# A change to a kernel

A Trainium2 kernel in Tile. Each change is traced through the code before it is run; then its result is given, and at the end why.

## The inputs

From the reference program:

~~~python
D_MODEL = 2048
BATCH = 1
SEQ = 512
DEPTH = 1
N_MIXERS = 4
D_FF = 4 * D_MODEL
NORM_EPS = 1e-6
FNET_GROUPS = 8
FNET_GC = D_MODEL // FNET_GROUPS
CONV_WIDTH = 31
GRID_W = 64
NA_HEADS = 16
NA_HEAD_DIM = D_MODEL // NA_HEADS
NA_WIN_H = 8
NA_WIN_W = 16
NA_QCOLS = 16
NA_KBAND = 2 * NA_WIN_W
S5_GC = 16
S5_GROUPS = D_MODEL // S5_GC
S5_STATE = 64
kernel_name = "hybrid_fnet_conformer_natten_s5_encoder"
~~~

## The kernel

This version passes the check below.

~~~python
from contextlib import ExitStack
import numpy as np
import concourse.bass as bass
import concourse.tile as tile
from concourse import mybir
from concourse._compat import with_exitstack
F32 = mybir.dt.float32
F32R = mybir.dt.float32r
AF = mybir.ActivationFunctionType
ALU = mybir.AluOpType
P = 128
S = 512
D = 2048
DFF = 8192
G = 8
GC = D // G
EPS = 1e-6
NP = 258
NQ = 256
NT = P + 2 + P
NF = D // P
NE = 8
ZR = 40
AHEAD = 2
WARM = 10
WL0_AFTER = 11
FOLDS = (4, 5, 6, 7)
LOWS = (9, 9)
START = "zxc"
ADDED = (0, 1, 2)
SUM_AT = 5
HIGH0 = (6, 7)
SPLIT_WX = 11
EARLY = (0, 1)
BEGIN = 2
X_COLS = 3
X_SPLIT = 5
HIGH1 = 2
LOW1 = (3, 3)
PACE = 2
SQ_MID = 12
RAW_V = (0, 2, 4)
ORDERED = (mybir.EngineType.PE, mybir.EngineType.Activation, mybir.EngineType.DVE, mybir.EngineType.Pool)
ORTHO = 1.0 / float(np.sqrt(S * GC))
_A = np.arange(128)
_B = np.r_[128, 255:128:-1]
_GROUPS = np.arange(G)[:, None] * GC
_COLS = (_GROUPS[:, :, None] + np.stack([_A, _B])[None]).ravel()
_HALF = np.arange(128)
_FIRST = np.r_[_HALF, 128, 256 - _HALF[1:]]
_ORDER = np.r_[_FIRST, S - _FIRST[1:], 256]
_C1 = [("cc", P + 1), ("ss", P - 1)]
_C2 = [("tab", 4 * NT), ("zq", 1), ("sx", 1)]
_C3 = [("ex", G * P), ("ones", P)]
def _offsets(parts):
    off, at = {}, 0
    for name, n in parts:
        off[name] = at
        at += n
    return off, at
def _constants():
    c = np.arange(P)
    odd = (c % 2).astype(np.float64)
    cc = np.cos(2 * np.pi * ((c[:, None] * c[None, :]) % GC) / GC)
    cc[0] = 1 - odd
    cc[:, 0] = 1 - odd
    ss = np.sin(2 * np.pi * ((c[:, None] * c[None, :]) % GC) / GC)
    c1 = [cc, odd[:, None], ss[:, 1:]]
    kp = np.r_[_HALF, 128, 0]
    kq = np.r_[128, _HALF[1:]]
    tabs = []
    for t in range(4):
        n = _ORDER.reshape(2, P, 2)[t // 2, :, t % 2, None]
        tabs += [np.cos(2 * np.pi * ((n * kp) % S) / S) * ORTHO, np.sin(2 * np.pi * ((n * kq) % S) / S) * ORTHO]
    zq = np.ones((P, 1))
    zq[0] = 0.0
    sx = np.where((np.arange(P)[:, None] % 16) < G, 1.0, -1.0)
    c2 = [*tabs, zq, sx]
    ex = np.zeros((P, G, P))
    for g in range(G):
        ex[g, g] = odd
        ex[32 + g, g] = odd
    c3 = [ex.reshape(P, G * P), np.ones((P, P))]
    return [np.concatenate(v, 1).astype(np.float32) for v in ([np.eye(P)], c1, c2, c3)]
@with_exitstack
def fnet_mlp_kernel(ctx: ExitStack, tc, xt, xz, g2t, bt, wl, wx, w1, w2, c0, c1, c2, c3, out):
    nc = tc.nc
    small = ctx.enter_context(tc.tile_pool(name="small", bufs=1))
    wraw = ctx.enter_context(tc.tile_pool(name="wraw", bufs=3))
    wspl = ctx.enter_context(tc.tile_pool(name="wspl", bufs=2))
    tmp = ctx.enter_context(tc.tile_pool(name="tmp", bufs=2))
    ps = ctx.enter_context(tc.tile_pool(name="ps", bufs=8, space=bass.MemoryType.PSUM))
    keep = ctx.enter_context(tc.tile_pool(name="keep", bufs=1))
    def f32(t):
        return t.bitcast(F32)
    def bank():
        return ps.tile([P, 512], F32, name="ps")
    def load_w(src):
        raw = wraw.tile([P, D], F32, name="raw", tag="raw")
        nc.sync.dma_start(out=raw, in_=src)
        return raw
    def w_tiles():
        hi = wspl.tile([P, D], F32R, name="w_hi", tag="w_hi")
        lo = wspl.tile([P, D], F32R, name="w_lo", tag="w_lo")
        return hi, lo
    def split_w(raw, hi=None, lo=None):
        if hi is None:
            hi, lo = w_tiles()
        nc.scalar.copy(out=hi, in_=raw)
        nc.vector.tensor_tensor(out=lo, in0=raw, in1=f32(hi), op=ALU.subtract)
        return hi, lo
    def mm3(out_ps, l_hi, l_lo, r_hi, r_lo, start, stop):
        nc.tensor.matmul(out_ps, l_hi, r_hi, start=start, stop=False)
        nc.tensor.matmul(out_ps, l_hi, r_lo, start=False, stop=False)
        nc.tensor.matmul(out_ps, l_lo, r_hi, start=False, stop=stop)
    def rsqrt(v, r, y, t):
        nc.scalar.activation(out=t, in_=v, func=AF.Sqrt)
        nc.vector.reciprocal(out=y, in_=t)
        nc.vector.tensor_tensor(out=t, in0=y, in1=y, op=ALU.mult)
        nc.vector.tensor_tensor(out=t, in0=t, in1=v, op=ALU.mult)
        nc.vector.tensor_scalar(out=t, in0=t, scalar1=-0.5, scalar2=1.5, op0=ALU.mult, op1=ALU.add)
        nc.vector.tensor_tensor(out=r, in0=y, in1=t, op=ALU.mult)
        return r
    def in_program_order(first):
        info = mybir.DependencyInfo(mybir.DependencyClass.NoSync, mybir.DependencyReason.DATA)
        ahead = {}
        for ins in nc.cur_bb.bb.instructions[first:]:
            if ins.engine in ORDERED:
                if ins.engine in ahead:
                    tc.add_manual_dep(ins, ahead[ins.engine], info, reason="program order")
                ahead[ins.engine] = ins.name
    start = len(nc.cur_bb.bb.instructions)
    warm = small.tile([P, 1], F32, name="warm")
    nc.vector.memset(warm, 1.0)
    nc.scalar.activation(out=warm, in_=warm, func=AF.Sqrt)
    idle = small.tile([P, P], F32, name="idle")
    nc.vector.memset(idle, 0.0)
    idle_ps = bank()
    for _ in range(WARM):
        nc.tensor.matmul(idle_ps[:, :P], idle, idle, start=True, stop=True)
    c0_sb = small.tile([P, P + NF], F32, name="c0_sb")
    g2_sb = small.tile([P, NF], F32, name="g2_sb")
    b_sb = small.tile([P, NF], F32, name="b_sb")
    ones_r = small.tile([P, P], F32R, name="ones_r")
    pq = tc.alloc_tile_pool(name="pq", bufs=1, side="right")
    p_hi = [pq.tile([P, NP], F32R, name=f"p_hi{g}") for g in range(G)]
    p_lo = [pq.tile([P, NP], F32R, name=f"p_lo{g}") for g in range(G)]
    q_hi = [pq.tile([P, NQ], F32R, name=f"q_hi{g}") for g in range(G)]
    q_lo = [pq.tile([P, NQ], F32R, name=f"q_lo{g}") for g in range(G)]
    xs = pq.tile([P, NP], F32R, name="xs")
    wxs = pq.tile([P, D], F32R, name="wxs")
    ph = tc.alloc_tile_pool(name="ph", bufs=1, side="right")
    ph2 = tc.alloc_tile_pool(name="ph2", bufs=2, side="right")
    o1, n1 = _offsets(_C1)
    o2, n2 = _offsets(_C2)
    o3, n3 = _offsets(_C3)
    ident, g1_sb = c0_sb[:, :P], c0_sb[:, P:]
    c1_sb = ph.tile([P, n1], F32, name="c1_sb")
    c2_sb = ph.tile([P, n2], F32, name="c2_sb")
    ex_r = ph.tile([P, G * P], F32R, name="ex_r")
    x1 = [keep.tile([P, S], F32, name=f"x1_{f}") for f in range(NF)]
    xz_sb = ph.tile([P, 2 * S + 2], F32, name="xz_sb")
    z8 = ph.tile([P, S], F32R, name="z8")
    wx_raw = ph.tile([P, 256], F32, name="wx_raw")
    wx_hi = ph.tile([P, 256], F32R, name="wx_hi")
    wx_lo = ph.tile([P, 256], F32R, name="wx_lo")
    early_raw = []
    nc.sync.dma_start(out=c0_sb, in_=c0)
    nc.scalar.dma_start(out=x1[1], in_=xt[P:2 * P, :])
    for what in START:
        if what == "x":
            nc.sync.dma_start(out=x1[0], in_=xt[0:P, :])
        elif what == "z":
            nc.scalar.dma_start(out=xz_sb[0:ZR], in_=xz)
        elif what == "c":
            nc.sync.dma_start(out=c1_sb, in_=c1)
    for f in range(2, NF):
        nc.sync.dma_start(out=x1[f], in_=xt[f * P:(f + 1) * P, :])
        if f == WL0_AFTER:
            early_raw.append(load_w(wl[0]))
    nc.vector.memset(f32(ex_r), 0.0)
    nc.vector.memset(f32(z8), 0.0)
    nc.gpsimd.memset(f32(wxs), 0.0)
    nc.gpsimd.dma_start(out=ex_r[0:ZR], in_=c3[0:ZR, o3["ex"]:o3["ex"] + G * P])
    for t in [*p_hi, *p_lo, xs]:
        nc.gpsimd.memset(f32(t)[:, 257:NP], 0.0)
    nc.sync.dma_start(out=c2_sb, in_=c2)
    nc.sync.dma_start(out=wx_raw, in_=wx.rearrange("r (b c) -> (r b) c", b=8))
    early_raw.append(load_w(wl[1]))
    ccx = c1_sb[:, o1["cc"]:o1["cc"] + P + 1]
    ssx = c1_sb[:, o1["ss"]:o1["ss"] + P - 1]
    tab = c2_sb[:, o2["tab"]:o2["tab"] + 4 * NT]
    zq = c2_sb[:, o2["zq"]:o2["zq"] + 1]
    sx = c2_sb[:, o2["sx"]:o2["sx"] + 1]
    def chunk(v, t):
        return v.rearrange("p (h k q) -> p h q k", h=2, q=2)[:, t // 2, t % 2]
    H = D // 2
    raw = ph.tile([P, G, 4, 256], F32, name="raw")
    ms = ph.tile([P, 4, G], F32, name="ms")
    ones = ph.tile([P, 2], F32, name="ones")
    nc.vector.memset(ones, 1.0)
    nc.vector.memset(ms, 0.0)
    quads = [wspl.tile([P, D], F32, name=f"sq{i}", tag=("w_hi", "w_lo")[i]) for i in range(2)]
    added = [quads[i // 4][:, i % 4 * S:(i % 4 + 1) * S] for i in range(8)]
    def add_squares(g):
        if g in ADDED:
            i = 2 * ADDED.index(g)
            for k in (0, 1):
                if i + k:
                    nc.vector.tensor_tensor(out=added[0], in0=added[0], in1=added[i + k], op=ALU.add)
    def square_sums():
        vp = bank()[:, :8]
        for t in range(4):
            nc.tensor.matmul(vp[:, 2 * t:2 * t + 2], chunk(added[0], t), ones, start=True, stop=True)
        nc.vector.tensor_copy(out=ms[:, :, ADDED[0]], in_=vp.rearrange("p (t k) -> p t k", k=2)[:, :, 0])
    def transposes(g):
        if g in ADDED:
            return None
        tp = [bank(), bank()]
        for i in range(2):
            for t in range(4):
                o = (t % 2) * 256 + i * P
                nc.tensor.transpose(out=tp[t // 2][:, o:o + P], in_=chunk(x1[2 * g + i], t), identity=ident)
        return tp
    def squares(g, tp):
        if g in ADDED:
            i = 2 * ADDED.index(g)
            for k in (0, 1):
                nc.scalar.activation(out=added[i + k], in_=x1[2 * g + k], func=AF.Square)
            return
        for t in range(4):
            v = tp[t // 2][:, t % 2 * 256:t % 2 * 256 + 256]
            nc.scalar.activation(out=v, in_=v, func=AF.Square, accum_out=ms[:, t, g:g + 1])
    def fold_channels(g):
        xa, xb = x1[2 * g], x1[2 * g + 1]
        s = ph2.tile([P, S], F32, name="s", tag="s")
        ee = ph2.tile([P, S], F32, name="ee")
        oo = ph2.tile([P, S], F32, name="oo")
        ga = g1_sb[:, 2 * g:2 * g + 1]
        nc.scalar.mul(out=s, in_=xb, mul=g1_sb[:, 2 * g + 1:2 * g + 2])
        nc.vector.scalar_tensor_tensor(out=oo, in0=xa, scalar=ga, in1=s, op0=ALU.mult, op1=ALU.subtract)
        zeros = zero_rows() if g == 0 else iter([])
        next(zeros, None)
        nc.vector.scalar_tensor_tensor(out=ee, in0=xa, scalar=ga, in1=s, op0=ALU.mult, op1=ALU.add)
        next(zeros, None)
        return ee, oo
    def zero_rows():
        z0, z1 = xz_sb[0:ZR, 0:S], xz_sb[0:ZR, S:2 * S]
        nc.scalar.mul(out=z1, in_=z1, mul=xz_sb[0:ZR, 2 * S + 1:2 * S + 2])
        nc.vector.scalar_tensor_tensor(
            out=z0, in0=z0, scalar=xz_sb[0:ZR, 2 * S:2 * S + 1], in1=z1, op0=ALU.mult, op1=ALU.subtract
        )
        yield
        nc.scalar.copy(out=z8[0:ZR], in_=z0)
        nc.vector.tensor_tensor(out=z8[32:ZR], in0=z0[32:ZR], in1=f32(z8)[32:ZR], op=ALU.subtract)
        yield
    def channel_dft(g, ee, oo):
        banks = [bank(), bank()]
        for t in range(4):
            o = (t % 2) * 256 + P + 1
            nc.tensor.matmul(banks[t // 2][:, o:o + P - 1], chunk(oo, t), ssx, start=True, stop=True)
        yield
        for t in range(4):
            o = (t % 2) * 256
            pb = banks[t // 2]
            nc.tensor.matmul(pb[:, o:o + P + 1], chunk(ee, t), ccx, start=True, stop=False)
            nc.tensor.matmul(pb[:, o:o + P], chunk(z8, t), ex_r[:, g * P:(g + 1) * P], start=False, stop=True)
        yield banks
    def keep_raw(g, banks):
        for h in range(2):
            copy = nc.vector.tensor_copy if h == 0 and g in RAW_V else nc.scalar.copy
            copy(out=raw[:, g, 2 * h:2 * h + 2], in_=banks[h].rearrange("p (t k) -> p t k", t=2))
    def split_wx():
        nc.scalar.copy(out=wx_hi, in_=wx_raw)
        nc.vector.tensor_tensor(out=wx_lo, in0=wx_raw, in1=f32(wx_hi), op=ALU.subtract)
        for o, part in ((0, wx_hi), (32, wx_hi), (64, wx_lo)):
            nc.gpsimd.dma_start(out=wxs[o:o + 2 * G].rearrange("r (b c) -> r b c", b=8), in_=part)
    def scale_tables():
        mv = ph.tile([P, 4], F32, name="mv")
        nc.vector.reduce_sum(out=mv, in_=ms, axis=mybir.AxisListType.X)
        nc.vector.tensor_scalar(out=mv, in0=mv, scalar1=1.0 / D, scalar2=EPS, op0=ALU.mult, op1=ALU.add)
        r1 = rsqrt(mv, *(ph.tile([P, 4], F32, name=f"{v}1") for v in ("r", "y", "t")))
        for t in (1, 0, 2, 3):
            ts = tab[:, t * NT:(t + 1) * NT]
            if t % 3:
                nc.vector.tensor_scalar(out=ts, in0=ts, scalar1=r1[:, t:t + 1], scalar2=None, op0=ALU.mult)
            else:
                nc.scalar.mul(out=ts, in_=ts, mul=r1[:, t:t + 1])
    def parity_products(lhs, lo, width):
        bk = bank()
        outs = bk[:, 0:width], bk[:, width:2 * width]
        for odd in (1, 0):
            for t in (odd, 3 - odd):
                nc.tensor.matmul(outs[odd], lhs(t), tab[:, t * NT + lo:t * NT + lo + width], start=t < 2, stop=t >= 2)
        return outs
    def cos_columns(even, odd, tag="ee"):
        full = ph2.tile([P, NP], F32, name="full", tag=tag)
        nc.vector.tensor_tensor(out=full[:, 0:P], in0=even[:, 0:P], in1=odd[:, 0:P], op=ALU.add)
        nc.vector.tensor_tensor(out=full[:, P + 1:256], in0=even[:, 1:P], in1=odd[:, 1:P], op=ALU.subtract)
        nc.vector.tensor_tensor(
            out=full[:, P:257:P], in0=even[:, P:P + 2], in1=odd[:, P:P + 2], op=ALU.subtract
        )
        return full[:, :257]
    def sin_columns(even, odd):
        full = ph2.tile([P, NP], F32, name="full", tag="oo")
        nc.vector.tensor_tensor(out=full[:, 0:P], in0=odd, in1=even, op=ALU.add)
        nc.vector.tensor_tensor(out=full[:, P:256], in0=odd, in1=even, op=ALU.subtract)
        return full[:, :256]
    def odd_columns(odd_ps):
        odd = ph2.tile([P, P + 2], F32, name="odd", tag="odd", bufs=4)[:, :odd_ps.shape[1]]
        nc.scalar.copy(out=odd, in_=odd_ps)
        return odd
    def position_dft(g):
        cp = parity_products(lambda t: raw[:, g, t, 0:P], 0, P + 2)
        sp = parity_products(lambda t: raw[:, g, t, P:], P + 2, P)
        return cp, sp
    def position_columns(cp, sp):
        c_odd, s_odd = odd_columns(cp[1]), odd_columns(sp[1])
        return cos_columns(cp[0], c_odd), sin_columns(sp[0], s_odd)
    def position_split(g, fp, fq):
        nc.scalar.copy(out=p_hi[g][:, :257], in_=fp)
        nc.scalar.mul(out=q_hi[g], in_=fq, mul=zq)
        nc.vector.tensor_tensor(out=p_lo[g][:, :257], in0=fp, in1=f32(p_hi[g])[:, :257], op=ALU.subtract)
        nc.vector.scalar_tensor_tensor(out=q_lo[g], in0=fq, scalar=zq, in1=f32(q_hi[g]), op0=ALU.mult, op1=ALU.subtract)
    def fold_parts(raw_w):
        fw = tmp.tile([P, H], F32, name="fold", tag="tmp")
        nc.vector.tensor_tensor(out=fw, in0=raw_w[:, :H], in1=raw_w[:, H:], op=ALU.add)
        yield
        nc.vector.tensor_tensor(out=raw_w[:, :H], in0=raw_w[:, :H], in1=raw_w[:, H:], op=ALU.subtract)
        yield fw, raw_w[:, :H]
    def fold(f):
        if f < NF:
            return list(fold_parts(load_w(wl[f])))[1]
        raw_w = load_w(w1[f - NF + 2])
        return raw_w[:, :H], raw_w[:, H:]
    def split_high(hi, src, parts=(0, 1)):
        w = src[0].shape[1]
        for i in parts:
            nc.scalar.copy(out=hi[:, i * w:(i + 1) * w], in_=src[i])
    def split_low(src, hi, lo, i):
        w = src[0].shape[1]
        cs = slice(i * w, (i + 1) * w)
        nc.vector.tensor_tensor(out=lo[:, cs], in0=src[i], in1=f32(hi[:, cs]), op=ALU.subtract)
    channels = {}
    pending = {}
    folded = {}
    w_split = {}
    folds = [fold_parts(v) for v in early_raw]
    def fold_step(i):
        v = next(folds[i // 2])
        if i % 2:
            folded[i // 2] = v
    def fillers(g):
        if g == SPLIT_WX:
            split_wx()
        for i in range(4):
            if g == FOLDS[i]:
                fold_step(i)
        if g == HIGH0[0]:
            w_split[0] = w_tiles()
        for i in range(2):
            if g == HIGH0[i]:
                split_high(w_split[0][0], folded[0], (i,))
        for i in range(2):
            if g == LOWS[i]:
                split_low(folded[0], *w_split[0], i)
    channels[0] = fold_channels(0)
    tps = {0: transposes(0)}
    dft0 = channel_dft(0, *channels.pop(0))
    next(dft0)
    tps[1] = transposes(1)
    for g in range(G):
        if g and g + 1 < G:
            tps[g + 1] = transposes(g + 1)
        if g + 1 < G:
            channels[g + 1] = fold_channels(g + 1)
        squares(g, tps.pop(g))
        if g == G - 1:
            scale_tables()
        if g >= AHEAD:
            keep_raw(g - AHEAD, pending.pop(g - AHEAD))
        add_squares(g)
        if g == SUM_AT and ADDED:
            square_sums()
        *_, pending[g] = dft0 if g == 0 else channel_dft(g, *channels.pop(g))
        fillers(g)
    nc.gpsimd.dma_start(out=ones_r, in_=c3[:, o3["ones"]:o3["ones"] + P])
    fillers(8)
    for g in sorted(pending)[:-1]:
        keep_raw(g, pending.pop(g))
    fillers(9)
    banks_f = (bank(), bank())
    def linear_p(f, gs, mp):
        hi, lo = w_split[f]
        for g in gs:
            cs = slice(g * P, (g + 1) * P)
            mm3(mp[:, :NP], hi[:, cs], lo[:, cs], p_hi[g], p_lo[g], g == 0, False)
    def linear_x(f, mp):
        nc.tensor.matmul(mp[:, :NP], wxs[:, f * P:(f + 1) * P], xs, start=False, stop=True)
    def linear_q(f, gs, mq):
        hi, lo = w_split[f]
        for g in gs:
            cs = slice(H + g * P, H + (g + 1) * P)
            mm3(mq[:, :NQ], hi[:, cs], lo[:, cs], q_hi[g], q_lo[g], g == 0, g == G - 1)
    mp, mq = banks_f
    xcol = ph.tile([P, 4, 16, G], F32, name="xcol")
    src = raw[:, :, :, P].rearrange("p g t -> p t g").unsqueeze(2)
    pend = {g: position_dft(g) for g in range(2)}
    cols = {}
    for g in range(G + 1):
        if g < G:
            cols[g] = position_columns(*pend.pop(g))
        if g == 0:
            keep_raw(G - 1, pending.pop(G - 1))
            nc.vector.tensor_copy(out=xcol, in_=src.broadcast_to([P, 4, 16, G]))
        fillers(g + 10)
        if g == HIGH1:
            w_split[1] = w_tiles()
            split_high(w_split[1][0], folded[1], (0,))
        if g == HIGH1 + 1:
            split_high(w_split[1][0], folded[1], (1,))
        for i in range(2):
            if g == LOW1[i]:
                split_low(folded[1], *w_split[1], i)
        if g:
            position_split(g - 1, *cols.pop(g - 1))
        if g == X_COLS:
            full = cos_columns(even, odd_columns(odd), "s")
        if g == X_SPLIT:
            nc.scalar.mul(out=xs[:, :257], in_=full, mul=sx)
            nc.vector.scalar_tensor_tensor(
                out=xs[32:64, :257], in0=full[32:64], scalar=sx[32:64], in1=f32(xs)[32:64, :257], op0=ALU.mult, op1=ALU.subtract
            )
        if g + 2 < G:
            pend[g + 2] = position_dft(g + 2)
        if g == 0:
            even, odd = parity_products(lambda t: xcol[:, t].rearrange("p a b -> p (a b)"), 0, P + 2)
        if g:
            linear_p(0, [g - 1], mp)
            linear_q(0, [g - 1], mq)
        if g == G:
            linear_x(0, mp)
    nc.sync.dma_start(out=g2_sb, in_=g2t)
    nc.sync.dma_start(out=b_sb, in_=bt)
    ph2.release()
    ph.release()
    hp_pool = ctx.enter_context(tc.tile_pool(name="hs", bufs=1))
    h_hi = [hp_pool.tile([P, S], F32R, name=f"h_hi{f}") for f in range(NF)]
    sqacc = hp_pool.tile([P, S], F32, name="sqacc")
    early = tc.alloc_tile_pool(name="early", bufs=1)
    raw_early = [early.tile([P, D], F32, name=f"e_raw{j}") for j in range(2)]
    hi_early = [early.tile([P, D], F32R, name=f"e_hi{j}") for j in range(2)]
    hp_early = [bank() for _ in range(2)]
    todo = [(j, f) for f in range(NF) for j in range(2)]
    def products(hp, w, h, f, start=False, stop=False):
        nc.tensor.matmul(hp, w[:, f * P:(f + 1) * P], h[f], start=start and f == 0, stop=stop and f == NF - 1)
    def early_products(n, done):
        while todo and n and todo[0][1] < done:
            j, f = todo.pop(0)
            products(hp_early[j], hi_early[j], h_hi, f, start=True)
            n -= 1
    def add_output_square(f):
        sqf = sqacc if f == 0 else tmp.tile([P, 2, S], F32, name="sqf", tag="tmp")[:, 0]
        nc.scalar.activation(out=sqf, in_=x1[f], func=AF.Square)
        if f:
            nc.vector.tensor_tensor(out=sqacc, in0=sqacc, in1=sqf, op=ALU.add)
    def evacuate(f, mp, mq):
        bf = b_sb[:, f:f + 1]
        xx = x1[f]
        both = bass.AP(tensor=mp.tensor, offset=mp.offset, ap=[mp.ap[0], (1, 2), (1, 256)])
        xv = xx.rearrange("p (t k) -> p t k", t=2)
        yield nc.vector.scalar_tensor_tensor(out=xv, in0=both, scalar=bf, in1=xv, op0=ALU.add, op1=ALU.add)
        yield nc.vector.tensor_tensor(out=xx[:, 1:256], in0=xx[:, 1:256], in1=mq[:, 1:256], op=ALU.subtract)
        yield nc.vector.tensor_tensor(out=xx[:, 256:511], in0=xx[:, 256:511], in1=mq[:, 1:256], op=ALU.add)
        yield nc.scalar.mul(out=h_hi[f], in_=xx, mul=g2_sb[:, f:f + 1])
    for j in range(2):
        nc.sync.dma_start(out=raw_early[j], in_=w1[j])
    folded[2] = fold(2)
    for f in range(NF):
        if f:
            mp, mq = bank(), bank()
            gs = range(G)
            linear_p(f, gs, mp)
            linear_x(f, mp)
            linear_q(f, gs, mq)
            if f >= BEGIN:
                early_products(PACE, f)
        n = f + 2
        w_split[n] = w_tiles()
        split_high(w_split[n][0], folded[n])
        for j in range(2):
            if f == EARLY[j]:
                nc.scalar.copy(out=hi_early[j], in_=raw_early[j])
        ev = evacuate(f, mp, mq)
        for i in range(2):
            next(ev)
            if n < NF:
                split_low(folded[n], *w_split[n], i)
        for _ in ev:
            pass
        if n >= NF:
            for i in range(2):
                split_low(folded[n], *w_split[n], i)
        if f + 3 < NF + 2:
            folded[f + 3] = fold(f + 3)
    pq.release()
    hl_pool = ctx.enter_context(tc.tile_pool(name="hl", bufs=1, side="right"))
    h_lo = [hl_pool.tile([P, S], F32R, name=f"h_lo{f}") for f in range(NF)]
    for f in range(NF):
        nc.vector.scalar_tensor_tensor(
            out=h_lo[f], in0=x1[f], scalar=g2_sb[:, f:f + 1], in1=f32(h_hi[f]), op0=ALU.mult, op1=ALU.subtract
        )
    lo_early = [
        hl_pool.tile([P, D], F32R, name="e_lo0"),
        wspl.tile([P, D], F32R, name="e_lo1", tag="w_lo"),
    ]
    for j in range(2):
        nc.vector.tensor_tensor(out=lo_early[j], in0=raw_early[j], in1=f32(hi_early[j]), op=ALU.subtract)
    started = [(hp_early[j], hi_early[j], lo_early[j]) for j in range(2)]
    started += [(bank(), *w_split[NF + i]) for i in range(2)]
    first = {2: 0, 3: 0}
    for last in (NF - 2, NF - 1, NF):
        for i in (2, 3):
            if i == 3:
                early_products(len(todo), last)
            hp, hi, _ = started[i]
            for f in range(first[i], last):
                products(hp, hi, h_hi, f, start=True)
            first[i] = last
    for pair in (started[2:], started[:2]):
        for hp, _, lo in pair:
            for f in range(NF):
                products(hp, lo, h_hi, f)
        for hp, hi, _ in pair:
            for f in range(NF):
                products(hp, hi, h_lo, f, stop=True)
    for f in range(SQ_MID):
        add_output_square(f)
    next_w = split_w(load_w(w1[len(started)]))
    for f in range(SQ_MID, NF):
        add_output_square(f)
    waiting = [hp for hp, _, _ in started]
    in_program_order(start)
    early.release()
    ml = ctx.enter_context(tc.tile_pool(name="ml", bufs=1))
    def mlp_norm_scale():
        sq = tmp.tile([P, 2, S], F32R, name="sq", tag="tmp")
        sq_hi, sq_lo = sq[:, 0], sq[:, 1]
        nc.scalar.copy(out=sq_hi, in_=sqacc)
        nc.vector.tensor_tensor(out=sq_lo, in0=sqacc, in1=f32(sq_hi), op=ALU.subtract)
        rp = bank()
        nc.tensor.matmul(rp, ones_r, sq_hi, start=True, stop=False)
        nc.tensor.matmul(rp, ones_r, sq_lo, start=False, stop=True)
        v = sqacc
        nc.vector.tensor_scalar(out=v, in0=rp, scalar1=1.0 / D, scalar2=EPS, op0=ALU.mult, op1=ALU.add)
        yt = tmp.tile([P, 2, S], F32, name="yt", tag="tmp")
        return rsqrt(v, ml.tile([P, S], F32, name="r2"), yt[:, 0], yt[:, 1])
    def mlp1_matmuls(j):
        hi, lo = next_w if j == len(started) else split_w(load_w(w1[j]))
        hp = bank()
        for f in range(NF):
            cs = slice(f * P, (f + 1) * P)
            mm3(hp, hi[:, cs], lo[:, cs], h_hi[f], h_lo[f], f == 0, f == NF - 1)
        return hp
    a_hi = [None] * 8
    a_lo = [None] * 8
    def mlp1_activation(jj, hp, r2):
        ra = tmp.tile([P, 2, S], F32, name="ra", tag="tmp")
        rel, act = ra[:, 0], ra[:, 1]
        nc.vector.scalar_tensor_tensor(out=rel, in0=hp, scalar=0.0, in1=r2, op0=ALU.max, op1=ALU.mult)
        nc.vector.tensor_tensor(out=act, in0=rel, in1=rel, op=ALU.mult)
        a_hi[jj] = ml.tile([P, S], F32R, name=f"a_hi{jj}")
        a_lo[jj] = ml.tile([P, S], F32R, name=f"a_lo{jj}")
        nc.scalar.copy(out=a_hi[jj], in_=act)
        nc.vector.tensor_tensor(out=a_lo[jj], in0=act, in1=f32(a_hi[jj]), op=ALU.subtract)
    r2 = None
    for e in range(NE):
        for jj in range(8):
            if e or jj >= len(waiting):
                hp = mlp1_matmuls(e * 8 + jj)
                if r2 is None:
                    waiting.append(hp)
                    r2 = mlp_norm_scale()
                    for i, hp in enumerate(waiting):
                        mlp1_activation(i, hp, r2)
                else:
                    mlp1_activation(jj, hp, r2)
        for dp in range(8):
            hi, lo = split_w(load_w(w2[e * 8 + dp]))
            yp = [bank(), bank()]
            last = e == NE - 1 and dp == 7
            order = [(k, u) for u in range(2) for k in range(8)] if last else [(k, u) for k in range(8) for u in range(2)]
            for k, u in order:
                cs = slice(k * 256 + u * P, k * 256 + (u + 1) * P)
                mm3(yp[u], hi[:, cs], lo[:, cs], a_hi[k], a_lo[k], k == 0, k == 7)
            for u in range(2):
                d = dp * 2 + u
                nc.vector.tensor_tensor(out=x1[d], in0=x1[d], in1=yp[u], op=ALU.add)
                if e == NE - 1:
                    nc.sync.dma_start(out=out[d * P:(d + 1) * P, :], in_=x1[d])
def kernel(**inputs):
    import concourse.bacc as bacc
    from concourse.bass_utils import run_bass_kernel_spmd
    x = np.asarray(inputs["x"])[0]
    wf = np.asarray(inputs["fnet_w"])[0][:, _COLS]
    w1 = np.asarray(inputs["mlp_w1"])[0][_COLS]
    w2 = np.asarray(inputs["mlp_w2"])[0][:, _COLS]
    g1 = np.asarray(inputs["mix_norm"])[0]
    xt = x.T[:, _ORDER]
    wf4 = wf.reshape(G, GC, NF, P)
    c0, c1, c2, c3 = _constants()
    xz = np.zeros((ZR, 2 * S + 2), x.dtype)
    for o in (0, 32):
        xz[o:o + G] = np.concatenate([xt[0::GC], xt[128::GC], g1[0::GC, None], g1[128::GC, None]], 1)
    arrays = {
        "xt": xt[_COLS],
        "xz": xz,
        "g2t": np.asarray(inputs["mlp_norm"])[0][_COLS].reshape(NF, P).T,
        "bt": np.asarray(inputs["fnet_b"])[0][_COLS].reshape(NF, P).T,
        "wl": np.stack([wf4[:, _A], wf4[:, _B]]).transpose(3, 2, 0, 1, 4).reshape(NF, P, D),
        "wx": np.concatenate([wf[0::GC], wf[128::GC]]),
        "w1": w1.reshape(NF, P, DFF // P, P).transpose(2, 1, 0, 3).reshape(DFF // P, P, D),
        "w2": w2.reshape(NE, 8, P, 8, 256).transpose(0, 3, 2, 1, 4).reshape(NE * 8, P, D),
        "c0": np.concatenate([c0, g1[_COLS].reshape(NF, P).T], 1),
        "c1": c1,
        "c2": c2,
        "c3": c3,
    }
    arrays = {f"in_{k}": np.ascontiguousarray(v) for k, v in arrays.items()}
    nc = bacc.Bacc("TRN2", target_bir_lowering=False, num_devices=1)
    args = [
        nc.dram_tensor(k, v.shape, mybir.dt.from_np(v.dtype), kind="ExternalInput").ap()
        for k, v in arrays.items()
    ]
    args.append(nc.dram_tensor("out_0", (D, S), F32, kind="ExternalOutput").ap())
    with tile.TileContext(nc) as tc:
        fnet_mlp_kernel(tc, *args)
    res = run_bass_kernel_spmd(nc, [arrays], core_ids=[0]).results[0]["out_0"]
    full = np.empty((S, D), np.float32)
    full[np.ix_(_ORDER, _COLS)] = res.T
    return full[None]
~~~

## The check

Each version is built for the chip and then run in the instruction-level simulator with its race detector on. The run must end, and the outputs must be finite and agree with the reference within bounds. A version can fail by a data race, a semaphore race, a deadlock, NaN or inf, wrong values, a read of memory that it has not written, or a refusal by the build. The simulator fills memory that was never written with NaN and refuses most reads of bytes that still belong to an earlier tile. Tile gives a tile its slot at its first write; tiles of one tag take their slots in the order in which the code first writes them, while other ready work may be reordered; a deadlock over slots is found when the kernel is built.

## Change 1, to the kernel above

~~~diff
--- before.py
+++ after.py
@@ -31,16 +31,16 @@
 SUM_AT = 5
 HIGH0 = (6, 7)
 SPLIT_WX = 11
-EARLY = (0, 1)
-BEGIN = 2
 X_COLS = 3
 X_SPLIT = 5
 HIGH1 = 2
 LOW1 = (3, 3)
-PACE = 2
-SQ_MID = 12
 RAW_V = (0, 2, 4)
 ORDERED = (mybir.EngineType.PE, mybir.EngineType.Activation, mybir.EngineType.DVE, mybir.EngineType.Pool)
+NU = 64
+BLK = 7 * 256
+T1, T3, T2, T4, B11, B21, B22, B12 = range(8)
+PRODUCTS = (("P1", 0, 0, B11), ("P2", 0, 1, B21), ("P4", 0, 2, T4), ("P6", 1, 2, T2), ("P7", 1, 0, T3), ("P5", 1, 1, T1), ("P3", 1, 3, B22))
 ORTHO = 1.0 / float(np.sqrt(S * GC))
 _A = np.arange(128)
 _B = np.r_[128, 255:128:-1]
@@ -51,7 +51,7 @@
 _ORDER = np.r_[_FIRST, S - _FIRST[1:], 256]
 _C1 = [("cc", P + 1), ("ss", P - 1)]
 _C2 = [("tab", 4 * NT), ("zq", 1), ("sx", 1)]
-_C3 = [("ex", G * P), ("ones", P)]
+_C3 = [("ex", G * P)]
 def _offsets(parts):
     off, at = {}, 0
     for name, n in parts:
@@ -80,15 +80,16 @@
     for g in range(G):
         ex[g, g] = odd
         ex[32 + g, g] = odd
-    c3 = [ex.reshape(P, G * P), np.ones((P, P))]
+    c3 = [ex.reshape(P, G * P)]
     return [np.concatenate(v, 1).astype(np.float32) for v in ([np.eye(P)], c1, c2, c3)]
 @with_exitstack
-def fnet_mlp_kernel(ctx: ExitStack, tc, xt, xz, g2t, bt, wl, wx, w1, w2, c0, c1, c2, c3, out):
+def fnet_mlp_kernel(ctx: ExitStack, tc, xt, xz, g2t, bt, wl, wx, w1, w2, c0, c1, c2, c3, act_d, out):
     nc = tc.nc
     small = ctx.enter_context(tc.tile_pool(name="small", bufs=1))
-    wraw = ctx.enter_context(tc.tile_pool(name="wraw", bufs=3))
+    wraw = ctx.enter_context(tc.tile_pool(name="wraw", bufs=2))
     wspl = ctx.enter_context(tc.tile_pool(name="wspl", bufs=2))
-    tmp = ctx.enter_context(tc.tile_pool(name="tmp", bufs=2))
+    tmp = ctx.enter_context(tc.tile_pool(name="tmp", bufs=1))
+    mix = ctx.enter_context(tc.tile_pool(name="mix", bufs=2))
     ps = ctx.enter_context(tc.tile_pool(name="ps", bufs=8, space=bass.MemoryType.PSUM))
     keep = ctx.enter_context(tc.tile_pool(name="keep", bufs=1))
     def f32(t):
@@ -133,22 +134,31 @@
     warm = small.tile([P, 1], F32, name="warm")
     nc.vector.memset(warm, 1.0)
     nc.scalar.activation(out=warm, in_=warm, func=AF.Sqrt)
-    idle = small.tile([P, P], F32, name="idle")
-    nc.vector.memset(idle, 0.0)
+    all_ones = small.tile([P, P], F32, name="all_ones")
+    nc.vector.memset(all_ones, 1.0)
     idle_ps = bank()
     for _ in range(WARM):
-        nc.tensor.matmul(idle_ps[:, :P], idle, idle, start=True, stop=True)
+        nc.tensor.matmul(idle_ps[:, :P], all_ones, all_ones, start=True, stop=True)
+    sums = tmp.tile([P, D], F32, name="sums")
     c0_sb = small.tile([P, P + NF], F32, name="c0_sb")
     g2_sb = small.tile([P, NF], F32, name="g2_sb")
     b_sb = small.tile([P, NF], F32, name="b_sb")
-    ones_r = small.tile([P, P], F32R, name="ones_r")
-    pq = tc.alloc_tile_pool(name="pq", bufs=1, side="right")
-    p_hi = [pq.tile([P, NP], F32R, name=f"p_hi{g}") for g in range(G)]
-    p_lo = [pq.tile([P, NP], F32R, name=f"p_lo{g}") for g in range(G)]
-    q_hi = [pq.tile([P, NQ], F32R, name=f"q_hi{g}") for g in range(G)]
-    q_lo = [pq.tile([P, NQ], F32R, name=f"q_lo{g}") for g in range(G)]
-    xs = pq.tile([P, NP], F32R, name="xs")
-    wxs = pq.tile([P, D], F32R, name="wxs")
+    blk_a = ctx.enter_context(tc.tile_pool(name="blk_a", bufs=3, side="right"))
+    def columns(n):
+        t = blk_a.tile([P, 3602], F32R, name="cols", tag="blk_a")
+        at = 0
+        def take(w):
+            nonlocal at
+            at += w
+            return t[:, at - w:at]
+        return take
+    take = [columns(i) for i in range(3)]
+    p_hi = [take[0](NP) for g in range(G)]
+    p_lo = [take[1](NP) for g in range(G)]
+    qs = [take[g // 5](NQ) for g in range(15)] + [take[2](NQ)]
+    q_hi, q_lo = qs[:G], qs[G:]
+    xs = take[0](NP)
+    wxs = take[2](D)
     ph = tc.alloc_tile_pool(name="ph", bufs=1, side="right")
     ph2 = tc.alloc_tile_pool(name="ph2", bufs=2, side="right")
     o1, n1 = _offsets(_C1)
@@ -158,7 +168,8 @@
     c1_sb = ph.tile([P, n1], F32, name="c1_sb")
     c2_sb = ph.tile([P, n2], F32, name="c2_sb")
     ex_r = ph.tile([P, G * P], F32R, name="ex_r")
-    x1 = [keep.tile([P, S], F32, name=f"x1_{f}") for f in range(NF)]
+    x3 = [keep.tile([P, 3, S], F32, name="x3", tag="x3", bufs=5) for _ in range(5)]
+    x1 = [x3[f // 3][:, f % 3] for f in range(NF - 1)] + [keep.tile([P, S], F32, name="x15", tag="x15")]
     xz_sb = ph.tile([P, 2 * S + 2], F32, name="xz_sb")
     z8 = ph.tile([P, S], F32R, name="z8")
     wx_raw = ph.tile([P, 256], F32, name="wx_raw")
@@ -322,17 +333,16 @@
         nc.scalar.mul(out=q_hi[g], in_=fq, mul=zq)
         nc.vector.tensor_tensor(out=p_lo[g][:, :257], in0=fp, in1=f32(p_hi[g])[:, :257], op=ALU.subtract)
         nc.vector.scalar_tensor_tensor(out=q_lo[g], in0=fq, scalar=zq, in1=f32(q_hi[g]), op0=ALU.mult, op1=ALU.subtract)
-    def fold_parts(raw_w):
-        fw = tmp.tile([P, H], F32, name="fold", tag="tmp")
+    def fold_parts(raw_w, n):
+        fw = sums[:, n % 2 * H:(n % 2 + 1) * H]
         nc.vector.tensor_tensor(out=fw, in0=raw_w[:, :H], in1=raw_w[:, H:], op=ALU.add)
         yield
         nc.vector.tensor_tensor(out=raw_w[:, :H], in0=raw_w[:, :H], in1=raw_w[:, H:], op=ALU.subtract)
         yield fw, raw_w[:, :H]
     def fold(f):
         if f < NF:
-            return list(fold_parts(load_w(wl[f])))[1]
-        raw_w = load_w(w1[f - NF + 2])
-        return raw_w[:, :H], raw_w[:, H:]
+            return list(fold_parts(load_w(wl[f]), f))[1]
+        return None
     def split_high(hi, src, parts=(0, 1)):
         w = src[0].shape[1]
         for i in parts:
@@ -345,7 +355,7 @@
     pending = {}
     folded = {}
     w_split = {}
-    folds = [fold_parts(v) for v in early_raw]
+    folds = [fold_parts(v, n) for n, v in enumerate(early_raw)]
     def fold_step(i):
         v = next(folds[i // 2])
         if i % 2:
@@ -384,7 +394,6 @@
             square_sums()
         *_, pending[g] = dft0 if g == 0 else channel_dft(g, *channels.pop(g))
         fillers(g)
-    nc.gpsimd.dma_start(out=ones_r, in_=c3[:, o3["ones"]:o3["ones"] + P])
     fillers(8)
     for g in sorted(pending)[:-1]:
         keep_raw(g, pending.pop(g))
@@ -444,26 +453,44 @@
     nc.sync.dma_start(out=b_sb, in_=bt)
     ph2.release()
     ph.release()
-    hp_pool = ctx.enter_context(tc.tile_pool(name="hs", bufs=1))
-    h_hi = [hp_pool.tile([P, S], F32R, name=f"h_hi{f}") for f in range(NF)]
-    sqacc = hp_pool.tile([P, S], F32, name="sqacc")
-    early = tc.alloc_tile_pool(name="early", bufs=1)
-    raw_early = [early.tile([P, D], F32, name=f"e_raw{j}") for j in range(2)]
-    hi_early = [early.tile([P, D], F32R, name=f"e_hi{j}") for j in range(2)]
-    hp_early = [bank() for _ in range(2)]
-    todo = [(j, f) for f in range(NF) for j in range(2)]
-    def products(hp, w, h, f, start=False, stop=False):
-        nc.tensor.matmul(hp, w[:, f * P:(f + 1) * P], h[f], start=start and f == 0, stop=stop and f == NF - 1)
-    def early_products(n, done):
-        while todo and n and todo[0][1] < done:
-            j, f = todo.pop(0)
-            products(hp_early[j], hi_early[j], h_hi, f, start=True)
-            n -= 1
-    def add_output_square(f):
-        sqf = sqacc if f == 0 else tmp.tile([P, 2, S], F32, name="sqf", tag="tmp")[:, 0]
-        nc.scalar.activation(out=sqf, in_=x1[f], func=AF.Square)
-        if f:
-            nc.vector.tensor_tensor(out=sqacc, in0=sqacc, in1=sqf, op=ALU.add)
+    blk_b = ctx.enter_context(tc.tile_pool(name="blk_b", bufs=5, side="right"))
+    def block(i):
+        return (blk_a if i % 8 < 3 else blk_b).tile(
+            [P, 2 * BLK], F32R, name="blk", tag="blk_a" if i % 8 < 3 else "blk_b"
+        )
+    total = bank()
+    half = [None] * 9
+    pairs = [None] * 8
+    def squares_at(f):
+        if f >= 14:
+            return sums[:, (f - 14) * S:(f - 13) * S].rearrange("p (t k) -> p t k", t=2)
+        return half[f // 2][:, 2 * (f % 2):2 * (f % 2) + 2]
+    def half_scaled(f):
+        if f % 2 == 0:
+            half[f // 2] = mix.tile([P, 8, 256], F32, name="halves", tag="mix")
+        to = half[f // 2][:, B11:B12 + 1:B12 - B11] if f % 2 == 0 else half[f // 2][:, B21:B22 + 1]
+        nc.scalar.mul(out=to, in_=x1[f].rearrange("p (t k) -> p t k", t=2), mul=g2_sb[:, f:f + 1])
+    def square(f):
+        nc.scalar.activation(out=squares_at(f), in_=x1[f].rearrange("p (t k) -> p t k", t=2), func=AF.Square)
+    def add_square(f):
+        nc.tensor.matmul(total, all_ones, squares_at(f), start=f == 0, stop=f == NF - 1)
+    def sub(out, a, b):
+        return nc.vector.tensor_tensor(out=out, in0=a, in1=b, op=ALU.subtract)
+    def add(out, a, b):
+        return nc.vector.tensor_tensor(out=out, in0=a, in1=b, op=ALU.add)
+    def combine(t, made):
+        w = t.shape[2]
+        sub(made[:, T1:T3 + 1], t[:, B12].unsqueeze(1).broadcast_to([P, 2, w]), t[:, B11:B22 + 1:2])
+        sub(made[:, T2], t[:, B11], made[:, T3])
+        sub(made[:, T4], t[:, B21], made[:, T2])
+    def make_pair(i):
+        t = half[i]
+        combine(t, t)
+        pairs[i] = block(i + 3)
+        hi, lo = (pairs[i][:, k * BLK:(k + 1) * BLK] for k in range(2))
+        src = t[:, :B12].rearrange("p s k -> p (s k)")
+        nc.scalar.copy(out=hi, in_=src)
+        sub(lo, src, f32(hi))
     def evacuate(f, mp, mq):
         bf = b_sb[:, f:f + 1]
         xx = x1[f]
@@ -472,9 +499,65 @@
         yield nc.vector.scalar_tensor_tensor(out=xv, in0=both, scalar=bf, in1=xv, op0=ALU.add, op1=ALU.add)
         yield nc.vector.tensor_tensor(out=xx[:, 1:256], in0=xx[:, 1:256], in1=mq[:, 1:256], op=ALU.subtract)
         yield nc.vector.tensor_tensor(out=xx[:, 256:511], in0=xx[:, 256:511], in1=mq[:, 1:256], op=ALU.add)
-        yield nc.scalar.mul(out=h_hi[f], in_=xx, mul=g2_sb[:, f:f + 1])
-    for j in range(2):
-        nc.sync.dma_start(out=raw_early[j], in_=w1[j])
+    raws = {}
+    quads_of = {}
+    def load_unit(n):
+        if n < NU:
+            raws[n] = load_w(w1[n])
+    def prepare(n):
+        if n >= NU:
+            return
+        r = raws.pop(n).rearrange("p (s k) -> p s k", s=4)
+        c = sums.rearrange("p (s k) -> p s k", s=4)
+        hi = [keep.tile([P, 3, S], F32R, name="a_hi", tag="x3", bufs=5), wspl.tile([P, 4, S], F32R, name="b_hi", tag="w_hi")]
+        lo = [keep.tile([P, 3, S], F32R, name="a_lo", tag="x3", bufs=5), wspl.tile([P, 4, S], F32R, name="b_lo", tag="w_lo")]
+        nc.scalar.copy(out=hi[0], in_=r[:, :3])
+        sub(c[:, 0], r[:, 3], r[:, 0])
+        add(c[:, 2], c[:, 0], r[:, 2])
+        add(c[:, 1], r[:, 3], r[:, 2])
+        sub(c[:, 3], r[:, 1], c[:, 2])
+        yield
+        nc.scalar.copy(out=hi[1], in_=c)
+        sub(lo[0], r[:, :3], f32(hi[0]))
+        sub(lo[1], c, f32(hi[1]))
+        quads_of[n] = hi, lo
+        yield
+    def multiply(n, banks):
+        hi, lo = quads_of.pop(n)
+        u = n % 4
+        for name, part, slot, mov in PRODUCTS:
+            if u == 0:
+                banks[name] = bank()
+            for v in range(2):
+                out_ps = banks[name][:, v * 256:(v + 1) * 256]
+                for k in range(2):
+                    cs = slice((2 * k + v) * P, (2 * k + v + 1) * P)
+                    w_hi, w_lo = hi[part][:, slot, cs], lo[part][:, slot, cs]
+                    b = pairs[2 * u + k]
+                    m_hi, m_lo = b[:, mov * 256:(mov + 1) * 256], b[:, BLK + mov * 256:BLK + (mov + 1) * 256]
+                    first, end = u == 0 and k == 0, u == 3 and k == 1
+                    for i, (w, m) in enumerate(((w_hi, m_hi), (w_hi, m_lo), (w_lo, m_hi))):
+                        nc.tensor.matmul(
+                            out_ps, w, m, start=first and v == 0 and i == 0, stop=end and v == 1 and i == 2, skip_group_check=True
+                        )
+    def first_copy(banks, act):
+        nc.scalar.copy(out=act[:, 0], in_=banks["P1"])
+    def gather(banks, act):
+        c11, c21, c22, c12 = (act[:, i] for i in range(4))
+        add(c12, banks["P6"], c11)
+        add(c11, banks["P2"], c11)
+        add(c22, banks["P7"], c12)
+        add(c21, banks["P4"], c22)
+        add(c12, banks["P5"], c12)
+        add(c22, banks["P5"], c22)
+        add(c12, banks["P3"], c12)
+    def activate(p, act, r2):
+        for h in range(2):
+            v = act[:, 2 * h:2 * h + 2].rearrange("p s (t k) -> p (s t) k", t=2)
+            rr = r2[:, h * 256:(h + 1) * 256].unsqueeze(1).broadcast_to([P, 4, 256])
+            nc.vector.scalar_tensor_tensor(out=v, in0=v, scalar=0.0, in1=rr, op0=ALU.max, op1=ALU.mult)
+        nc.scalar.activation(out=act, in_=act, func=AF.Square)
+        nc.scalar.dma_start(out=act_d[p].rearrange("p (s k) -> p s k", s=4), in_=act)
     folded[2] = fold(2)
     for f in range(NF):
         if f:
@@ -483,14 +566,11 @@
             linear_p(f, gs, mp)
             linear_x(f, mp)
             linear_q(f, gs, mq)
-            if f >= BEGIN:
-                early_products(PACE, f)
+            add_square(f - 1)
         n = f + 2
-        w_split[n] = w_tiles()
-        split_high(w_split[n][0], folded[n])
-        for j in range(2):
-            if f == EARLY[j]:
-                nc.scalar.copy(out=hi_early[j], in_=raw_early[j])
+        if n < NF:
+            w_split[n] = w_tiles()
+            split_high(w_split[n][0], folded[n])
         ev = evacuate(f, mp, mq)
         for i in range(2):
             next(ev)
@@ -498,106 +578,113 @@
                 split_low(folded[n], *w_split[n], i)
         for _ in ev:
             pass
-        if n >= NF:
-            for i in range(2):
-                split_low(folded[n], *w_split[n], i)
-        if f + 3 < NF + 2:
+        if f < 14:
+            half_scaled(f)
+        square(f)
+        nc.sync.dma_start(out=out[f * P:(f + 1) * P, :], in_=x1[f])
+        if f + 3 < NF:
             folded[f + 3] = fold(f + 3)
-    pq.release()
-    hl_pool = ctx.enter_context(tc.tile_pool(name="hl", bufs=1, side="right"))
-    h_lo = [hl_pool.tile([P, S], F32R, name=f"h_lo{f}") for f in range(NF)]
-    for f in range(NF):
-        nc.vector.scalar_tensor_tensor(
-            out=h_lo[f], in0=x1[f], scalar=g2_sb[:, f:f + 1], in1=f32(h_hi[f]), op0=ALU.mult, op1=ALU.subtract
-        )
-    lo_early = [
-        hl_pool.tile([P, D], F32R, name="e_lo0"),
-        wspl.tile([P, D], F32R, name="e_lo1", tag="w_lo"),
-    ]
-    for j in range(2):
-        nc.vector.tensor_tensor(out=lo_early[j], in0=raw_early[j], in1=f32(hi_early[j]), op=ALU.subtract)
-    started = [(hp_early[j], hi_early[j], lo_early[j]) for j in range(2)]
-    started += [(bank(), *w_split[NF + i]) for i in range(2)]
-    first = {2: 0, 3: 0}
-    for last in (NF - 2, NF - 1, NF):
-        for i in (2, 3):
-            if i == 3:
-                early_products(len(todo), last)
-            hp, hi, _ = started[i]
-            for f in range(first[i], last):
-                products(hp, hi, h_hi, f, start=True)
-            first[i] = last
-    for pair in (started[2:], started[:2]):
-        for hp, _, lo in pair:
-            for f in range(NF):
-                products(hp, lo, h_hi, f)
-        for hp, hi, _ in pair:
-            for f in range(NF):
-                products(hp, hi, h_lo, f, stop=True)
-    for f in range(SQ_MID):
-        add_output_square(f)
-    next_w = split_w(load_w(w1[len(started)]))
-    for f in range(SQ_MID, NF):
-        add_output_square(f)
-    waiting = [hp for hp, _, _ in started]
+        if f % 2 == 0 and 2 <= f < 12:
+            make_pair(f // 2 - 1)
+        if f == NF - 3:
+            load_unit(0)
+            load_unit(1)
+    add_square(NF - 1)
+    unit = prepare(0)
+    next(unit)
+    next(unit)
+    make_pair(5)
+    for f in (14, 15):
+        half_scaled(f)
+    make_pair(6)
+    make_pair(7)
+    load_unit(2)
     in_program_order(start)
-    early.release()
-    ml = ctx.enter_context(tc.tile_pool(name="ml", bufs=1))
-    def mlp_norm_scale():
-        sq = tmp.tile([P, 2, S], F32R, name="sq", tag="tmp")
-        sq_hi, sq_lo = sq[:, 0], sq[:, 1]
-        nc.scalar.copy(out=sq_hi, in_=sqacc)
-        nc.vector.tensor_tensor(out=sq_lo, in0=sqacc, in1=f32(sq_hi), op=ALU.subtract)
-        rp = bank()
-        nc.tensor.matmul(rp, ones_r, sq_hi, start=True, stop=False)
-        nc.tensor.matmul(rp, ones_r, sq_lo, start=False, stop=True)
-        v = sqacc
-        nc.vector.tensor_scalar(out=v, in0=rp, scalar1=1.0 / D, scalar2=EPS, op0=ALU.mult, op1=ALU.add)
-        yt = tmp.tile([P, 2, S], F32, name="yt", tag="tmp")
-        return rsqrt(v, ml.tile([P, S], F32, name="r2"), yt[:, 0], yt[:, 1])
-    def mlp1_matmuls(j):
-        hi, lo = next_w if j == len(started) else split_w(load_w(w1[j]))
-        hp = bank()
-        for f in range(NF):
-            cs = slice(f * P, (f + 1) * P)
-            mm3(hp, hi[:, cs], lo[:, cs], h_hi[f], h_lo[f], f == 0, f == NF - 1)
-        return hp
-    a_hi = [None] * 8
-    a_lo = [None] * 8
-    def mlp1_activation(jj, hp, r2):
-        ra = tmp.tile([P, 2, S], F32, name="ra", tag="tmp")
-        rel, act = ra[:, 0], ra[:, 1]
-        nc.vector.scalar_tensor_tensor(out=rel, in0=hp, scalar=0.0, in1=r2, op0=ALU.max, op1=ALU.mult)
-        nc.vector.tensor_tensor(out=act, in0=rel, in1=rel, op=ALU.mult)
-        a_hi[jj] = ml.tile([P, S], F32R, name=f"a_hi{jj}")
-        a_lo[jj] = ml.tile([P, S], F32R, name=f"a_lo{jj}")
-        nc.scalar.copy(out=a_hi[jj], in_=act)
-        nc.vector.tensor_tensor(out=a_lo[jj], in0=act, in1=f32(a_hi[jj]), op=ALU.subtract)
-    r2 = None
-    for e in range(NE):
-        for jj in range(8):
-            if e or jj >= len(waiting):
-                hp = mlp1_matmuls(e * 8 + jj)
-                if r2 is None:
-                    waiting.append(hp)
-                    r2 = mlp_norm_scale()
-                    for i, hp in enumerate(waiting):
-                        mlp1_activation(i, hp, r2)
-                else:
-                    mlp1_activation(jj, hp, r2)
-        for dp in range(8):
-            hi, lo = split_w(load_w(w2[e * 8 + dp]))
-            yp = [bank(), bank()]
-            last = e == NE - 1 and dp == 7
-            order = [(k, u) for u in range(2) for k in range(8)] if last else [(k, u) for k in range(8) for u in range(2)]
-            for k, u in order:
-                cs = slice(k * 256 + u * P, k * 256 + (u + 1) * P)
-                mm3(yp[u], hi[:, cs], lo[:, cs], a_hi[k], a_lo[k], k == 0, k == 7)
-            for u in range(2):
-                d = dp * 2 + u
-                nc.vector.tensor_tensor(out=x1[d], in0=x1[d], in1=yp[u], op=ALU.add)
-                if e == NE - 1:
-                    nc.sync.dma_start(out=out[d * P:(d + 1) * P, :], in_=x1[d])
+    yt = mix.tile([P, 4, S], F32, name="yt", tag="mix")
+    r2 = yt[:, 0]
+    nc.vector.tensor_scalar(out=yt[:, 3], in0=total, scalar1=1.0 / D, scalar2=EPS, op0=ALU.mult, op1=ALU.add)
+    r2 = rsqrt(yt[:, 3], keep.tile([P, S], F32, name="r2", tag="x15"), yt[:, 1], yt[:, 2])
+    banks, act = {}, None
+    done = None
+    for n in range(NU):
+        p, u = divmod(n, 4)
+        if n:
+            load_unit(n + 2)
+        unit = prepare(n + 1)
+        next(unit, None)
+        if u == 0:
+            act = mix.tile([P, 4, S], F32, name="act", tag="mix")
+        multiply(n, banks)
+        if u == 3:
+            first_copy(banks, act)
+        next(unit, None)
+        if u == 0 and done:
+            activate(*done, r2)
+            done = None
+        if u == 3:
+            gather(banks, act)
+            done = p, act
+    activate(*done, r2)
+    loaded = {}
+    ready = {}
+    def load_act(p):
+        if p < 16:
+            loaded[p] = mix.tile([P, 4, S], F32, name="a_raw", tag="mix")
+            nc.scalar.dma_start(out=loaded[p], in_=act_d[p].rearrange("p (s k) -> p s k", s=4))
+    def split_act(p):
+        if p >= 16:
+            return
+        src = loaded.pop(p)
+        hi, lo = (block(2 * p + k)[:, :4 * S].rearrange("p (s k) -> p s k", s=4) for k in range(2))
+        nc.scalar.copy(out=hi, in_=src)
+        sub(lo, src, f32(hi))
+        ready[p] = hi, lo
+    def positions(t, k):
+        v = k % 2 * 256
+        return t[:, 0:4:3, v:v + 256] if k < 2 else t[:, 1:3, v:v + 256]
+    split2 = {}
+    NG = 64
+    def load2(m):
+        if m < NG:
+            raws[m] = load_w(w2[m])
+    def prepare2(m):
+        if m < NG:
+            split2[m] = split_w(raws.pop(m))
+    load_act(0)
+    load2(0)
+    load_act(1)
+    load2(1)
+    split_act(0)
+    prepare2(0)
+    split_act(1)
+    for m in range(NG):
+        e, dp = divmod(m, 8)
+        load2(m + 2)
+        if dp in (0, 2):
+            load_act(2 * e + 2 + dp // 2)
+        prepare2(m + 1)
+        if dp in (4, 6):
+            split_act(2 * e + 2 + dp // 2 - 2)
+        hi, lo = split2.pop(m)
+        yp = [bank(), bank()]
+        last = m == NG - 1
+        order = [(k, u) for u in range(2) for k in range(8)] if last else [(k, u) for k in range(8) for u in range(2)]
+        for k, u in order:
+            cs = slice(k * 256 + u * P, k * 256 + (u + 1) * P)
+            a_hi, a_lo = (positions(t, k % 4) for t in ready[2 * e + k // 4])
+            mm3(yp[u], hi[:, cs], lo[:, cs], a_hi, a_lo, k == 0, k == 7)
+        ys = keep.tile([P, 3, S], F32, name="ys", tag="x3", bufs=5)
+        for u in range(2):
+            nc.scalar.copy(out=ys[:, u], in_=yp[u])
+            if last:
+                nc.gpsimd.dma_start(out=out[(2 * dp + u) * P:(2 * dp + u + 1) * P, :], in_=ys[:, u], accum_op=ALU.add)
+        if not last:
+            to = out[2 * dp * P:(2 * dp + 2) * P, :].rearrange("(u p) s -> p u s", p=P)
+            nc.gpsimd.dma_start(out=to, in_=ys[:, :2], accum_op=ALU.add)
+def _quads(w):
+    q = w.reshape(4, 2, 2, P, 16, 2, 2, P).transpose(4, 0, 3, 5, 2, 1, 6, 7)
+    q = np.stack([q[:, :, :, 0, 0], q[:, :, :, 0, 1], q[:, :, :, 1, 1], q[:, :, :, 1, 0]], 3)
+    return q.reshape(NU, P, D)
 def kernel(**inputs):
     import concourse.bacc as bacc
     from concourse.bass_utils import run_bass_kernel_spmd
@@ -619,7 +706,7 @@
         "bt": np.asarray(inputs["fnet_b"])[0][_COLS].reshape(NF, P).T,
         "wl": np.stack([wf4[:, _A], wf4[:, _B]]).transpose(3, 2, 0, 1, 4).reshape(NF, P, D),
         "wx": np.concatenate([wf[0::GC], wf[128::GC]]),
-        "w1": w1.reshape(NF, P, DFF // P, P).transpose(2, 1, 0, 3).reshape(DFF // P, P, D),
+        "w1": _quads(w1),
         "w2": w2.reshape(NE, 8, P, 8, 256).transpose(0, 3, 2, 1, 4).reshape(NE * 8, P, D),
         "c0": np.concatenate([c0, g1[_COLS].reshape(NF, P).T], 1),
         "c1": c1,
@@ -627,11 +714,12 @@
         "c3": c3,
     }
     arrays = {f"in_{k}": np.ascontiguousarray(v) for k, v in arrays.items()}
-    nc = bacc.Bacc("TRN2", target_bir_lowering=False, num_devices=1)
+    nc = bacc.Bacc("TRN2", target_bir_lowering=False, num_devices=1, dynamic_dma_scratch_size=4096)
     args = [
         nc.dram_tensor(k, v.shape, mybir.dt.from_np(v.dtype), kind="ExternalInput").ap()
         for k, v in arrays.items()
     ]
+    args.append(nc.dram_tensor("act_d", (16, P, D), F32).ap())
     args.append(nc.dram_tensor("out_0", (D, S), F32, kind="ExternalOutput").ap())
     with tile.TileContext(nc) as tc:
         fnet_mlp_kernel(tc, *args)
~~~

### Trace

1. Inventory, in diff order.
- Constants: `EARLY`, `BEGIN`, `PACE` and `SQ_MID` go. Winograd slot numbers, `BLK` = 1792 and `PRODUCTS` come; `_C3` loses "ones".
- Pools: `wraw` 3 to 2, `tmp` 2 to 1, new `mix` (2). `idle` becomes `all_ones`; new `sums`.
- `pq` becomes three `cols` tiles in `blk_a`. `x1` becomes slices of five `x3` tiles plus `x15`.
- `fold_parts` writes halves of `sums`.
- New `blk_b`, `total` bank, `half`, `pairs`, `make_pair`, `prepare`, `multiply`, `gather`, `activate`.
- The f loop writes `x1` to `out`. MLP1 runs 64 units and spills to `act_d`; MLP2 accumulates into `out` by gpsimd DMA.
- Host: `_quads`, scratch 4096, DRAM tensor `act_d`.

2. Do the column carvings fit 3602? take[0]: 8×258 + 5×256 + 258 = 3602. take[1]: 2064 + 1280 = 3344. take[2]: 5×256 + 256 + 2048 = 3584. All fit. Column 257 of `p_hi`, `p_lo` and `xs` is still memset, and `wxs` is memset before its DMAs.

3. Is there space? Left side: small 1248, wraw 16384, wspl 32768, sums 8192, mix 16384, keep 5×6144 + 2048 = 32768; total 107744. Right side, first phase: blk_a 3×14432 = 43296; ph about 53632; ph2 12288 + 4×544 = 14464. Sum 219136. Later phase: 107744 + 43296 + 5×14336 = 222720. The Trainium skill's SBUF page gives 224 KiB active, 229376 bytes, less the descriptor scratch; with scratch at 4096 that is 225280. Both phases fit, the second by about 2,400 bytes.

4. Does `wraw` with two slots stall? Loading `wl[f+3]` in trip f needs the slot of `wl[f+1]`, last read by `split_low` in trip f-1. Units 0 and 1 load at f = 13, after raws 14 and 15 are read. `load_unit(2)` follows `prepare(0)`. At trip n, `load_unit(n + 2)` takes unit n's slot, consumed at n-1. No cycle.

5. Does `sums` get overwritten early? Fold f+3 writes the half opposite to f+2; the half it reuses was read by `split_low` for f+1. Square 14 uses columns 0:512 (fold 14 was read at f = 12), square 15 uses 512:1024 (same half). `prepare(0)` rewrites `sums` after `add_square(15)` in program order, and Tile tracks the WAR.

6. `mix` rotation. half[0] is made at f = 0, half[1] at 2, and `make_pair(0)` at f = 2 precedes half[2] at f = 4. half[5] starts at f = 10 after pair 3 at f = 8. half[6] starts at 12 after pair 4 at 10. half[7] is first written by `half_scaled(14)`, after `make_pair(5)`; the squares of 14 and 15 go to `sums`, which avoids a cycle. `yt` follows pair 6. act 0 is first written at n = 3, act 1 at n = 7 after `activate` at n = 4.

7. Could `combine` destroy squares before PE reads them? Even f uses slots 0,1 and odd f slots 2,3; the scaled values use 4,7 and 5,6. At f = 2, `add_square(1)` is issued before `make_pair(0)`. For pair 6, `add_square(13)` is in trip 14. Reads come first.

8. Block slots. Pairs 0..4 use block indices 3..7, five `blk_b` slots. Pairs 5..7 use 8..10, modulo 0..2, in `blk_a`; the `cols` tiles have their last reader in the f = 15 linear, issued earlier. MLP2 blocks 0..7 repeat every four tiles; e = 1 refills 0..3 at dp 4, 6 after e = 0 has finished with them.

9. `x3` rotation. `prepare(0)` takes x3[0] and x3[1], whose last readers are squares, scaling and out DMAs of f = 0..5. Unit 2 is the first to reach x3[4], after `half_scaled(14)`. Two tiles per unit, two live units, five slots. `r2` on `x15` follows `half_scaled(15)`.

10. PSUM. `total` plus `mp`, `mq` pairs stay under 8. At n = 3 seven banks are held; at n = 4 the new P1 uses the eighth and P2 the bank released by `first_copy`. The rest are freed by `gather`, which waits only on `multiply(3)` and on ACT copies that precede it. No ring.

11. Accumulation flags. Each product bank holds v = 0 at 0:256 and v = 1 at 256:512. `start=first and v == 0 and i == 0` fires once. The Trainium skill's PSUM page says it clears the whole bank's bits, and a flagless matmul overwrites where clear; so v = 1's first write overwrites and later ones add, across u = 0..3. A second start for v = 1 would be harmless at k = 0 only; there is none.

12. Algebra. T1 = B12−B11, T3 = B12−B22, T2 = B11−T3 = B22−T1, T4 = B21−T2. Weights: c0 = A21−A11, c2 = A21+A22−A11, c1 = A21+A22, c3 = A12−c2. These are Winograd's S and T with S3 and T3 both negated and T4 negated, which makes P4 added. `gather`: U2 = P6+P1; C11 = P1+P2; U3 = U2+P7; C21 = U3+P4; C12 = U2+P5+P3; C22 = U3+P5. Correct, and c11 is read as P1 before its overwrite.

13. Layout. `_quads` reshapes rows as (u, k, j, p), f = 4u+2k+j, matching pair 2u+k with even f as block 1. The stack gives A11, A12, A22, A21; columns are (2k+v)·128, matching `cs`. Output feature is group·512 + i·256 + v·128. For w2, k//4 picks the group, `positions` takes slots 0,3 for i = 0 and 1,2 for i = 1, in position-half order. `activate` scales slots 0,1 with r2's first half and 2,3 with the second. All agree.

14. Operand legality. All F32R tiles are written by copy or subtract into F32R. `sub` and `add` have at most one PSUM input. The accumulate DMA is on gpsimd, as the DMA page requires. The [P,2,256] moving operand into a [P,512] bank has equal counts.

15. DRAM ordering, the subtle place. `act_d[p]` is written on the scalar queue and read much later; `out` rows are written by sync, then accumulated eight times by gpsimd. The DMA page says a queue does not order completion, so semaphores are needed. These accesses are ordinary DMAs traced by Tile, which records RAW and WAW by access history; nothing printed bypasses it. Same rows recur only eight groups apart. The last group splits by u into disjoint rows.

16. MLP2 supply: `load2(m + 2)` reuses the raw that `prepare2(m)` consumed, and `load_act` waits on earlier splits. `ys` writes only [:, :2], and only that is read.

17. No fault stands. The riskiest access is the accumulate into `out` over the sync-written rows, closed by Tile's dependency on `out=out[f * P:(f + 1) * P, :]`; next is the margin of about 2,400 bytes. The forecast is a pass, with residual doubt over builder checks on shapes.

Verdict before the run: it passes the check (chance of passing: 80 in 100).

### Result

The version passed the check.

## Why change 1 passed

A near version deadlocked:

~~~text
DeadlockException: Deadlock detected!
Tile halves_1749 (needed by I-1750, InstActivation from kernel.py::468) is waiting for a slot of tag 'mix' of pool 'mix' (bufs=2); all of that tag's slots are held by halves_1475, halves_1618.
Tile raw_1842 (needed by I-1843, InstDMACopy from kernel.py::101) is waiting for a slot of tag 'raw' (without tag= or offset=, a tile's tag is its name) of pool 'wraw' (bufs=2); all of that tag's slots are held by raw_1690, raw_1692.
If the tiles on a line above must be live at the same time, raise bufs= for their tag or give some of them another tag.
  line 718, in kernel: with tile.TileContext(nc) as tc:
~~~

From that version to this one (the hunks that bear on the fault; 2 others are left out):

~~~diff
--- before.py
+++ after.py
@@ -462,4 +462,8 @@
     half = [None] * 9
     pairs = [None] * 8
+    def squares_at(f):
+        if f >= 14:
+            return sums[:, (f - 14) * S:(f - 13) * S].rearrange("p (t k) -> p t k", t=2)
+        return half[f // 2][:, 2 * (f % 2):2 * (f % 2) + 2]
     def half_scaled(f):
         if f % 2 == 0:
@@ -468,9 +472,7 @@
         nc.scalar.mul(out=to, in_=x1[f].rearrange("p (t k) -> p t k", t=2), mul=g2_sb[:, f:f + 1])
     def square(f):
-        sq = half[f // 2][:, 2 * (f % 2):2 * (f % 2) + 2]
-        nc.scalar.activation(out=sq, in_=x1[f].rearrange("p (t k) -> p t k", t=2), func=AF.Square)
+        nc.scalar.activation(out=squares_at(f), in_=x1[f].rearrange("p (t k) -> p t k", t=2), func=AF.Square)
     def add_square(f):
-        sq = half[f // 2][:, 2 * (f % 2):2 * (f % 2) + 2]
-        nc.tensor.matmul(total, all_ones, sq, start=f == 0, stop=f == NF - 1)
+        nc.tensor.matmul(total, all_ones, squares_at(f), start=f == 0, stop=f == NF - 1)
     def sub(out, a, b):
         return nc.vector.tensor_tensor(out=out, in0=a, in1=b, op=ALU.subtract)
@@ -577,5 +579,6 @@
         for _ in ev:
             pass
-        half_scaled(f)
+        if f < 14:
+            half_scaled(f)
         square(f)
         nc.sync.dma_start(out=out[f * P:(f + 1) * P, :], in_=x1[f])
@@ -591,6 +594,9 @@
     next(unit)
     next(unit)
-    for i in (5, 6, 7):
-        make_pair(i)
+    make_pair(5)
+    for f in (14, 15):
+        half_scaled(f)
+    make_pair(6)
+    make_pair(7)
     load_unit(2)
     in_program_order(start)
~~~

The easiest place to break is tag 'mix', with two slots. Entering trip 14, half[5] and half[6] hold both. Trip 14 must not write half[7] yet, because pair 5 is built only after the loop: `make_pair(5)` takes `block(8)`, a `blk_a` slot whose old columns are still read by the f = 15 linear products.

The near version called `half_scaled(14)` in the loop. Its message has a `halves` tile, needed by an InstActivation, waiting while two `halves` tiles hold the tag; likely half[7] against half[5] and half[6]. The release of half[5] needs the copy in `make_pair(5)`, later on the same ACT queue, and `in_program_order(start)` forbids moving it ahead. That closes the cycle. The `raw` line is likely a consequence: `load_unit(2)` waits for units 0 and 1, and `prepare(0)` stands behind the stuck work.

Here `if f < 14:` skips both late scalings. `squares_at` puts squares 14 and 15 in `sums`, so `add_square(14)` and `add_square(15)` need no mix slot. After the loop `make_pair(5)` frees half[5] before `half_scaled(14)` writes half[7].

The rule, a slot at first write and a build-time deadlock, comes from the check and the message. A simulator pass settles nothing about the chip.

The trace in hindsight. The forecast was right. Step 6 decided it: half[7] is first written after `make_pair(5)`, and the squares go to `sums`.

Step 11 is false in "A second start for v = 1 would be harmless at k = 0 only". v is the outer loop, so v = 0 has already summed k = 0 and 1. A start at v = 1 would clear its bits, and unit 1 would overwrite that sum.

Step 14 is false in "All F32R tiles are written by copy or subtract": `wxs` is filled by memset and DMA, `xs` and `q_hi` by `nc.scalar.mul`.

The space sums recount to 219136 and 222720. The result settles the doubt about builder checks and the margin of about 2,400 bytes, for the build and simulator only.

To carry over. When a rotating tag with few slots feeds a step deferred past a loop, and engine order is pinned, check that no first write in the loop needs a slot which only the deferred step frees, and include scratch uses of the same tile such as the squares.
